# A change to a kernel

A Trainium2 kernel in Tile. Each change is traced through the code before it is run; then its result is given, and at the end why.

## The inputs

From the reference program:

~~~python
D_MODEL = 1024
BATCH = 1
SEQ = 512
DEPTH = 1
DEC_BATCH = 8
DEC_SEQ = 8
PAST_LEN = 4096
PAGE_SIZE = 128
SSM_INNER = D_MODEL
SSM_HEAD_DIM = 64
SSM_HEADS = SSM_INNER // SSM_HEAD_DIM
SSM_GROUPS = 2
SSM_STATE = 128
SSM_CONV = 4
SSM_CHUNK = 64
SSM_CONV_DIM = SSM_INNER + 2 * SSM_GROUPS * SSM_STATE
ML_HEADS = 4
ML_V_DIM = D_MODEL // ML_HEADS
ML_QK_DIM = ML_V_DIM // 2
ML_INNER = ML_HEADS * ML_V_DIM
ML_QK_WIDTH = ML_HEADS * ML_QK_DIM
ML_CHUNK = 64
MIX_WIDTH = SSM_INNER + ML_INNER
IN_WIDTH = SSM_INNER + SSM_CONV_DIM + SSM_HEADS + 2 * ML_QK_WIDTH + ML_INNER + 2 * ML_HEADS + ML_INNER
N_MEM = 256
X_HEADS = 4
X_HEAD_DIM = D_MODEL // X_HEADS
X_WIDTH = X_HEADS * X_HEAD_DIM
FFN_HIDDEN = ((8 * D_MODEL + 3 * 256 - 1) // (3 * 256)) * 256
EPS = 1e-6
kernel_name = 'hymba_ssd_mlstm_memxattn_step'
~~~

The reference program's inputs, by name, type and shape:

~~~text
x_prompt: float32 [1, 512, 1024]
x_sample: float32 [8, 8, 1024]
mem_prompt: float32 [1, 256, 1024]
state_ssm: float32 [1, 8, 16, 64, 128]
state_conv: float32 [1, 8, 3, 1536]
state_mlstm_c: float32 [1, 8, 4, 128, 256]
state_mlstm_n: float32 [1, 8, 4, 128]
state_mlstm_m: float32 [1, 8, 4]
cache_mem_k: float32 [1, 8, 256, 4, 256]
cache_mem_v: float32 [1, 8, 256, 4, 256]
g_pre_mix: float32 [1, 1024]
w_in: float32 [1, 1024, 5656]
conv_w: float32 [1, 4, 1536]
conv_b: float32 [1, 1536]
dt_bias: float32 [1, 16]
a_log: float32 [1, 16]
d_skip: float32 [1, 16]
g_ssm_out: float32 [1, 1024]
b_igate: float32 [1, 4]
b_fgate: float32 [1, 4]
g_mlstm_out: float32 [1, 1024]
w_out: float32 [1, 2048, 1024]
g_post_mix: float32 [1, 1024]
g_mem: float32 [1, 1024]
w_mem_k: float32 [1, 1024, 1024]
w_mem_v: float32 [1, 1024, 1024]
g_pre_x: float32 [1, 1024]
w_xq: float32 [1, 1024, 1024]
w_xo: float32 [1, 1024, 1024]
g_post_x: float32 [1, 1024]
g_pre_ffn: float32 [1, 1024]
w_gate: float32 [1, 1024, 2816]
w_up: float32 [1, 1024, 2816]
w_down: float32 [1, 2816, 1024]
g_post_ffn: float32 [1, 1024]
~~~

## The kernel

This version passes the check below. Parts that the changes do not touch are left out, as marked.

~~~python
from contextlib import ExitStack
import ml_dtypes
import numpy as np
import concourse.bacc as bacc
import concourse.bass as bass
import concourse.tile as tile
from concourse import mybir
from concourse.bass_utils import run_bass_kernel_spmd
F32 = mybir.dt.float32
F32R = mybir.dt.float32r
BF16 = mybir.dt.bfloat16
AF = mybir.ActivationFunctionType
ALU = mybir.AluOpType
AX = mybir.AxisListType
PSUM = bass.MemoryType.PSUM
P = 128
T = 576
TP = 512
TS = 64
NB = 8
KT = 8
EPS = 1e-6
NEG = -1e30
CHUNKS = [(0, 128), (128, 128), (256, 128), (384, 128), (512, 64)]
HALVES = [(0, 256), (256, 320)]
HCHUNKS = [CHUNKS[:2], CHUNKS[2:]]
EHALVES = [(0, 288), (288, 288)]
ECHUNKS = [[(0, 128), (128, 128), (160, 128)], [(288, 128), (416, 128), (448, 128)]]
NFFN = 22
CB = 603
CS = 515
# ... lines 32 to 41 left out
NPAR = _n
# ... lines 43 to 71 left out
def _const16():
    c = np.zeros((P, NC16), np.float32)
    s = {k: c[:, a:b] for k, (a, b) in _c16.items()}
    s["identb"][:] = np.eye(P)
    i = np.arange(P)
    s["maskp"][:] = np.where(i[:, None] <= i[None, :], 0.0, NEG)
    j = np.arange(TS)
    s["masks"][:TS] = np.where((j[:, None] // 8 == j[None, :] // 8) & (j[:, None] <= j[None, :]), 0.0, NEG)
    for k in (0, 32, 64):
        for h in range(16):
            s["sel"][k + h, h] = 1.0
    return c.astype(ml_dtypes.bfloat16)
def _rmask():
    m = np.ones((36, T), np.float32)
    m[:, [0, 128, 256, 384]] = 0.0
    m[:, 512::8] = 0.0
    return m
CUT = 512
CCUT = 128
NWARM = 24
NSS = 5
NWX = 3
TCOPT = dict(schedule_with_timeline_sim=True)
def build(nc, tc, ctx, I, O):
    V, A, G, S, TE = nc.vector, nc.scalar, nc.gpsimd, nc.sync, nc.tensor
    mm = TE.matmul
    cp = ctx.enter_context(tc.tile_pool(name="const", bufs=1))
    wp = ctx.enter_context(tc.tile_pool(name="weights", bufs=1))
    big = ctx.enter_context(tc.tile_pool(name="big", bufs=1))
    pg = ctx.enter_context(tc.tile_pool(name="pg", bufs=3, space=PSUM))
    pa = ctx.enter_context(tc.tile_pool(name="pa", bufs=3, space=PSUM))
    spb = ExitStack()
    pb = spb.enter_context(tc.tile_pool(name="pb", bufs=2, space=PSUM))
    pn = []
    dr = ctx.enter_context(tc.tile_pool(name="dr", bufs=1, space=bass.MemoryType.DRAM))
    def SL(slot, name, dt=F32, shape=(P, KT, T)):
        return big.tile(list(shape), dt, name=name, tag="s%d" % slot, bufs=1)
    def GP(name="g"):
        return pg.tile([P, 512], F32, name=name, tag="g")
    def MP(name="m"):
        return pa.tile([P, 512], F32, name=name, tag="a")
    def BP(name="b"):
        return pb.tile([P, 512], F32, name=name, tag="b")
    def B0(name):
        return pn[0].tile([P, 512], F32, name=name, tag="n0")
    def B1(name):
        return pn[0].tile([P, 512], F32, name=name, tag="n1")
    c32 = cp.tile([P, NC32], F32, name="c32")
    c16 = cp.tile([P, NC16], BF16, name="c16")
    par = cp.tile([P, NPAR], F32, name="par")
    def C32(k):
        a, b = _c32[k]
        return c32[:, a:b]
    def C16(k):
        a, b = _c16[k]
        return c16[:, a:b]
    def PAR(k, j=None, w=1):
        a, b = _cols[k]
        return par[:, a:b] if j is None else par[:, a + j:a + j + w]
    ident, identb, sel, ones = C32("ident"), C16("identb"), C16("sel"), C32("ones")
    loads = []
    def split_w(src, n=1024, cut=CUT, acc=False, pool=None, to=None, raw=None):
        if raw is None:
            raw = wp.tile([P, 1024], F32, name="raw", tag="raw", bufs=2)
        loads.append(S.dma_start(raw[:, :n], src))
        if to:
            split(*to, raw[:, :n])
            return to
        hi, lo = [(pool or wp).tile([P, 1024], F32R, name=k, tag=k, bufs=NWX if pool else 3) for k in ("whi", "wlo")]
        A.copy(hi[:, :n], raw[:, :n])
        for e, a, b in ((V, 0, cut), (G, cut, n)):
            if b > a and e is G and acc:
                A.activation(lo[:, a:b], hi[:, a:b].bitcast(F32), AF.Copy, scale=-1.0)
                G.dma_start(lo[:, a:b], src[:, a:b], accum_op=ALU.add)
            elif b > a:
                e.tensor_tensor(lo[:, a:b], raw[:, a:b], hi[:, a:b].bitcast(F32), op=ALU.subtract)
        return hi, lo
    def split(hi, lo, src, eng=None):
        A.copy(hi, src)
        (eng or V).tensor_tensor(lo, src, hi.bitcast(F32), op=ALU.subtract)
    def gemm(ps, units, xh, xl, t0, n, k0=0, k1=None, order=None):
        tiles = [(hi[:, j * P:(j + 1) * P], lo[:, j * P:(j + 1) * P]) for hi, lo, nk in units for j in range(nk)]
        order = order or range(len(tiles))
        for i, k in list(enumerate(order))[k0:k1]:
            (wh, wl), ah, al = tiles[k], xh(k, t0, n), xl(k, t0, n)
            mm(ps, wh, ah, start=i == 0, stop=False)
            mm(ps, wh, al, start=False, stop=False)
            m = mm(ps, wl, ah, start=False, stop=i == len(tiles) - 1)
        return m
    def gemm2(units, xh, xl, evac, name, halves=(0, 1), alloc=None, order=None, parts=HALVES):
        for i in halves:
            t0, n = parts[i]
            ps = (alloc or GP)(name)[:, :n]
            m = gemm(ps, units, xh, xl, t0, n, order=order)
            evac(t0, n, ps)
        return m
    def act(t):
        return lambda k, t0, n: t[:, k, t0:t0 + n]
    pows, ssq_mm, rops, rows = [], [], [], []
    def rstd_cols(ssq, chunks, name, d=1024.0, alloc=None):
        nch = len(chunks)
        ps = (alloc or BP)("ps_ss")
        for j in range(nch):
            for i, t_ in enumerate(ssq):
                ssq_mm.append(mm(ps[:, j:j + 1], t_[:, chunks[j][0]:chunks[j][0] + P], ones, start=i == 0,
                                 stop=i == len(ssq) - 1, skip_group_check=True))
        return newton(ps[:, :nch], [P, nch], name, d)
    def newton(src, shape, name, d):
        v = cp.tile(shape, F32, name=name + "_v", tag="nt_v", bufs=2)
        y = cp.tile(shape, F32, name=name + "_y", tag="nt_y", bufs=2)
        a = cp.tile(shape, F32, name=name + "_a", tag="nt_a", bufs=2)
        r = cp.tile(shape, F32, name=name + "_r")
        w = shape[1]
        V.tensor_scalar(v, src, 1.0 / d, EPS, op0=ALU.mult, op1=ALU.add)
        pows.append(G.tensor_tensor(y, v, C32("nhalf")[:shape[0], :w], op=ALU.pow))
        V.tensor_tensor(a, y, y, op=ALU.mult)
        V.scalar_tensor_tensor(a, a, -0.5, v, op0=ALU.mult, op1=ALU.mult)
        rops.append(V.scalar_tensor_tensor(r, a, 1.5, y, op0=ALU.add, op1=ALU.mult))
        return r
    def rstd_rows(rc, chunks, out, alloc=None):
        for c0 in range(0, len(chunks), 3):
            part = chunks[c0:c0 + 3]
            b = part[0][0]
            w = part[-1][0] + part[-1][1] - b
            ps = (alloc or BP)("ps_rb")
            for j, (t0, n) in enumerate(part):
                rows.append(TE.transpose(ps[:, t0 - b:t0 - b + n], rc[:n, c0 + j:c0 + j + 1].to_broadcast([n, P]),
                                         ident[:n, :n]))
            A.copy(out[:, b:b + w], ps[:, :w])
        return ps
    def new_ssq(pool, name, w=640):
        s = pool.tile([P, w], F32, name=name, tag="ssq", bufs=2)
        return s
    def add_sq(pool, ssq, src, j, w=T, eng=None, t0=0, q=None):
        if j == 0:
            A.activation(ssq[:, t0:t0 + w], src, AF.Square)
        else:
            if q is None:
                q = pool.tile([P, T if w > 320 else 320], F32, name="sq", tag="sq", bufs=2)
            a = A.activation(q[:, :w], src, AF.Square)
            return a, (eng or V).tensor_tensor(ssq[:, t0:t0 + w], ssq[:, t0:t0 + w], q[:, :w], op=ALU.add)
    def load_mem(hl, raw):
        for k in range(KT):
            A.activation(hl[:, 0, k, :], raw[:, k, :], AF.Copy, scale=PAR("g_mem", k))
            V.scalar_tensor_tensor(hl[:, 1, k, :], raw[:, k, :], PAR("g_mem", k), hl[:, 0, k, :].bitcast(F32),
                                   op0=ALU.mult, op1=ALU.subtract)
    stv = ExitStack()
    ml = stv.enter_context(tc.tile_pool(name="ml", bufs=1, reuse_waits="tile"))
    CT = ml.tile([P, 5, 104], F32, name="CT")
    cumst = ml.tile([80, T], BF16, name="cumst")
    sxst = ml.tile([68, T], BF16, name="sxst")
    mrow = ml.tile([4, TS], F32, name="mrow")
    ncum = ml.tile([P, 4, 16], F32, name="ncum")
    wend = ml.tile([P, 5, 16], F32, name="wend")
    decp = ml.tile([P, 4, 16], F32, name="decp")
    wendm = ml.tile([P, 5, 4], F32, name="wendm")
    scalem = ml.tile([P, 4, 4], F32, name="scalem")
    expnm = ml.tile([P, 4, 4], F32, name="expnm")
# ... lines 230 to 233 left out
    U, UL = act(uh), act(ul)
    rxb = ml.tile([P, T], F32, name="rxb")
    wz = ml.tile([P, 256], BF16, name="wz")
# ... lines 237 to 241 left out
    wi = [[wp.tile([P, 1024], F32R, name=k, tag=k, bufs=3) for k in ("whi", "wlo")] for _ in range(2)]
    raws = [wp.tile([P, 1024], F32, name="raw", tag="raw", bufs=2) for _ in range(2)]
# ... lines 244 to 270 left out
    sp = st.enter_context(tc.tile_pool(name="startp", bufs=1, reuse_waits="tile"))
    ssqx = sp.tile([P, 640], F32, name="ssqx")
# ... lines 273 to 294 left out
    def in_tile(i, evac, cut=CUT):
        if i < 5:
            for (t0, n), ps in zip(HALVES, ps0[i - 1]):
                if ps is None:
                    ps = GP("ps_in")[:, :n]
                    with tc.issue_after(rows[-1].ins):
                        gemm(ps, [(*w3, KT)], U, UL, t0, n)
                evac(t0, n, xs[:, 5 + i, t0:t0 + n] if i < 3 else ps)
        else:
            with tc.issue_after(pows[0].ins), tc.issue_after(rops[0].ins):
                w = split_w(I["win"][i], cut=cut, acc=True)
            gemm2([(*w, KT)], U, UL, evac, "ps_in")
    vts = ml.tile([P, 4, 258], F32, name="vts")
    ghalf = ml.tile([P, KT], F32, name="ghalf")
    V.tensor_scalar(ghalf, PAR("g_ml"), 0.5, None, op0=ALU.mult)
    stb = ExitStack()
    bcp = stb.enter_context(tc.tile_pool(name="bcp", bufs=1, reuse_waits="tile"))
    bc = bcp.tile([P, 4, T], F32, name="bc")
    cdup = bcp.tile([16, 2, TS], F32, name="cdup")
    stgp = ExitStack()
    gp_ = stgp.enter_context(tc.tile_pool(name="gates", bufs=1, reuse_waits="tile"))
    xg = gp_.tile([68, T], F32, name="xg", tag="xg")
    gb = cp.tile([P, 1], F32, name="gb")
    mcol = cp.tile([P, 1], F32, name="mcol")
# ... lines 319 to 337 left out
    cv = st.enter_context(tc.tile_pool(name="conv", bufs=1, reuse_waits="tile"))
    convo = cv.tile([P, 12, 27], F32, name="convo")
    cst = cv.tile([P, 12, NB, 3], F32, name="cst")
    S.dma_start(cst, I["convst"])
    def conv_tile(j, dst):
        cb = cv.tile([P, 604], F32, name="cb", tag="cb", bufs=2)
# ... lines 344 to 346 left out
        def ev(t0, n, ps):
            V.tensor_tensor(cb[:, 3 + t0:259 + t0], ps[:, 0:256], rxb[:, t0:t0 + 256], op=ALU.mult)
            if t0:
                V.tensor_tensor(sm[:, :, 3:11], ps[:, 256:320].rearrange("p (b t) -> p b t", t=8),
                                rxb[:, TP:T].rearrange("p (b t) -> p b t", t=8), op=ALU.mult)
# ... lines 352 to 355 left out
        ac = cv.tile([P, 604], F32, name="ac", tag="ac", bufs=2)
# ... lines 357 to 364 left out
    def qk_tile(j):
        in_tile(13 + j, lambda t0, n, ps: V.scalar_tensor_tensor(
            qk[:, j, t0:t0 + n], ps, float(P ** -0.5) if j < 4 else 1.0, rxb[:, t0:t0 + n], op0=ALU.mult, op1=ALU.mult))
# ... lines 368 to 376 left out
    def row(name, n=68, dt=F32, tag=None):
        return gp_.tile([n, T], dt, name=name, tag=tag or name)
# ... lines 379 to 469 left out
    sd = st.enter_context(tc.tile_pool(name="ssd", bufs=1, reuse_waits="tile"))
    maskp4 = C16("maskp").unsqueeze(1).to_broadcast([P, 4, P])
    states = []
    def ssd_prompt(g):
# ... lines 474 to 477 left out
        btok = sd.tile([P, 4, P], F32, name="btok", tag="btok")
# ... lines 479 to 483 left out
        cbs = sd.tile([P, 512], F32, name="cbs", tag="cbs")
        A.copy(cbs, ps)
        xdt, hs = [], [None]
        for c in range(4):
# ... lines 488 to 490 left out
            xd = sd.tile([P, 8, 64], F32, name="xdt", tag="xdt", bufs=4)
# ... lines 492 to 494 left out
            xe = sd.tile([P, 8, 64], F32, name="xe", tag="xe", bufs=1)
# ... lines 496 to 498 left out
            h = sd.tile([P, 8, 64], F32, name="hs", tag="hs", bufs=4)
# ... lines 500 to 507 left out
        for j in range(4):
# ... lines 509 to 511 left out
            for k in range(2):
# ... lines 513 to 515 left out
                lm = ml.tile([P, 512], F32, name="lm", tag="tmp", bufs=2)
# ... lines 517 to 530 left out
            ec = sd.tile([P, 384], F32, name="ec", tag="ec", bufs=1)
# ... lines 532 to 541 left out
    def stacks(pool, a, b, hb, nb=1):
        r, o = slice(32 * hb, 32 * hb + 32), slice(32 - 32 * hb, 64 - 32 * hb)
        l = slice(64, 96)
        sa_ = pool.tile([96, a.shape[-1]], F32R, name="sta", tag="sta", bufs=nb)
        sb_ = pool.tile([96, b.shape[-1]], F32R, name="stb", tag="stb", bufs=nb)
        A.copy(sa_[r, :], a[r, :])
        A.copy(sa_[o, :], a[r, :])
        V.tensor_tensor(sa_[l, :], a[r, :], sa_[r, :].bitcast(F32), op=ALU.subtract)
        A.copy(sb_[r, :], b[r, :])
        V.tensor_tensor(sb_[o, :], b[r, :], sb_[r, :].bitcast(F32), op=ALU.subtract)
        A.copy(sb_[l, :], b[r, :])
        return sa_, sb_
    st2 = ExitStack()
    sd = st2.enter_context(tc.tile_pool(name="ssds", bufs=1, side="right", reuse_waits="tile"))
    masks8 = C16("masks")[:TS, :].unsqueeze(1).to_broadcast([TS, 8, TS])
    xdts = sd.tile([TS, 16, 64], F32, name="xdts", tag="t4", bufs=3)
    xes = sd.tile([TS, 16, 64], F32, name="xes", tag="t4", bufs=3)
    btk = sd.tile([TS, 2, P], F32, name="btk")
# ... lines 560 to 571 left out
    cpad = sd.tile([P, 2, NB, 32], F32, name="cpad")
# ... lines 573 to 579 left out
    decs = sd.tile([P, 16, NB], F32, name="decs")
    psi = BP("ps_yis")
    for g in range(2):
# ... lines 583 to 588 left out
        lm = sd.tile([TS, 8, TS], F32, name="lms", tag="ts", bufs=1)
        V.tensor_tensor(lm, pb3[:TS], CT[:TS, 4, 8 * g:8 * g + 8].unsqueeze(2).to_broadcast([TS, 8, TS]), op=ALU.subtract)
        G.tensor_tensor(lm, lm, masks8, op=ALU.add)
# ... lines 592 to 599 left out
    yds = sd.tile([P, 8, TS], F32, name="yds", tag="ts", bufs=1)
# ... lines 601 to 604 left out
    ecg = sd.tile([P, 8], F32, name="ecg")
# ... lines 606 to 609 left out
    for b in range(4):
        hns = [sd.tile([P, 16, 64], F32, name="h0", tag="t4", bufs=3) for _ in range(2)]
# ... lines 612 to 619 left out
        for hb in range(2):
            bb, hn, (bst, xst) = 4 * hb + b, hns[hb], hbs[hb]
            bm = sd.tile([96, 256], F32R, name="bm", tag="bm", bufs=1)
# ... lines 623 to 630 left out
    yin = sd.tile([P, 8, 64], F32, name="yin", tag="ts", bufs=1)
# ... lines 632 to 641 left out
    zp = stv.enter_context(tc.tile_pool(name="zp", bufs=1, reuse_waits="tile"))
# ... lines 643 to 649 left out
    def gemm_tok(src, xh_, xl_, chunks, evac, acc=False, units=None):
        units = units or [split_w(src[:, i, :], acc=acc) for i in range(2)]
        for c0 in range(0, len(chunks), 2):
            ps = GP("ps_v")
            for c, (t0, n) in enumerate(chunks[c0:c0 + 2]):
# ... lines 655 to 671 left out
    def v_evac(h):
        def ev(c, ps):
            if c < 4:
                for i in range(2):
                    A.activation(vt4[:, c + i, h, 0:256], ps[:, 256 * i:256 * i + 256], AF.Copy, scale=rx[:, c + i:c + i + 1])
            else:
                A.copy(vts[:TS, h, 0:256], ps[TS:P, 0:256])
                V.tensor_tensor(vts[:TS, h, 0:256], vts[:TS, h, 0:256], ps[:TS, 0:256], op=ALU.add)
                A.activation(vts[:TS, h, 0:256], vts[:TS, h, 0:256], AF.Copy, scale=rx[:TS, 4:5])
        return ev
# ... lines 682 to 684 left out
    mp_ = st.enter_context(tc.tile_pool(name="mlp", bufs=1, reuse_waits="tile"))
    def head_norm(num, ex, n4, pool, name):
        ss = pool.tile([P, n4], F32, name="hn_ss", tag="hn_ss", bufs=2)
        jk = pool.tile([P, 256], F32, name="hn_jk", tag="hn_jk", bufs=1)
        for c in range(n4):
            A.activation(jk, num[:, c, 0:256], AF.Square, accum_out=ss[:, c:c + 1])
        d = pool.tile([P, n4], F32, name="hn_d", tag="hn_d", bufs=2)
# ... lines 692 to 695 left out
        v = pool.tile([P, n4], F32, name="hn_v", tag="hn_v", bufs=2)
        yy = pool.tile([P, n4], F32, name="hn_y", tag="hn_y", bufs=2)
        a = pool.tile([P, n4], F32, name="hn_a", tag="hn_a", bufs=2)
# ... lines 699 to 707 left out
    for h in range(4):
# ... lines 709 to 711 left out
        qs = mp_.tile([P, 384], F32, name="qs", tag="qs", bufs=2)
        A.activation(qs, psb[:, P:TP], AF.Exp)
        G.tensor_tensor(qs, qs, q[:, P:TP], op=ALU.mult)
        dm = mp_.tile([P, 512], F32, name="dm", tag="dm", bufs=2)
# ... lines 716 to 727 left out
        kw = mp_.tile([P, 4, P], F32, name="kw", tag="kw", bufs=2)
        V.tensor_tensor(kw, psk.rearrange("p (c k) -> p c k", c=4), wendm[:, 0:4, h:h + 1].to_broadcast([P, 4, P]),
                        op=ALU.mult)
        num = mp_.tile([P, 4, 257], F32, name="num", tag="num", bufs=2)
        for c in range(4):
# ... lines 733 to 739 left out
            cn = mp_.tile([P, 258], F32, name="cst_", tag="cst_", bufs=4)
# ... lines 741 to 756 left out
    ms = st2.enter_context(tc.tile_pool(name="mls", bufs=1, side="right", reuse_waits="tile"))
# ... lines 758 to 762 left out
    es = ms.tile([P, 4, TS], F32, name="es")
    A.activation(es, pb3, AF.Exp)
    masks4 = C16("masks")[:TS, :].unsqueeze(1).to_broadcast([TS, 4, TS])
    ds_ = ms.tile([TS, 4, TS], F32, name="ds_")
    V.tensor_tensor(ds_, pb3[:TS], CT[:TS, 4, 64:68].unsqueeze(2).to_broadcast([TS, 4, TS]), op=ALU.add)
    G.tensor_tensor(ds_, ds_, masks4, op=ALU.add)
# ... lines 769 to 773 left out
    qpad = ms.tile([P, 4, NB, 32], F32, name="qpad")
# ... lines 775 to 781 left out
    kws = ms.tile([TS, 4, P], F32, name="kws")
    V.tensor_tensor(kws, psk[:TS, :].rearrange("p (h k) -> p h k", h=4),
                    wendm[:TS, 4, :].unsqueeze(2).to_broadcast([TS, 4, P]), op=ALU.mult)
    for hb in range(2):
# ... lines 786 to 791 left out
        for b in range(4):
            bb = 4 * hb + b
            c0 = ms.tile([P, 4, 258], F32, name="c0", tag="t4", bufs=3)
# ... lines 795 to 798 left out
            km = ms.tile([96, 512], F32R, name="km", tag="km", bufs=1)
# ... lines 800 to 807 left out
        num = ms.tile([P, 1, 257], F32, name="nums", tag="nums", bufs=1)
        V.tensor_copy(num[:, 0, :], psn[:, 0:257])
        m4 = ms.tile([4, 4, 32], F32, name="m4t", tag="m4t", bufs=1)
# ... lines 811 to 814 left out
        ex = ms.tile([P, 1], F32, name="exs", tag="exs", bufs=2)
        A.activation(ex, psx[:, 0:1], AF.Exp, scale=-1.0)
        f = head_norm(num, ex, 1, ms, "s")
        hn = ms.tile([P, 256], F32, name="hns", tag="hns", bufs=1)
# ... lines 819 to 825 left out
    def tmp():
        return ml.tile([P, 512], F32, name="tmp", tag="tmp", bufs=2)
    def z_evac(j):
        def ev(t0, n, ps):
            t = tmp()[:, 0:n]
            V.tensor_tensor(ps, ps, rxb[:, t0:t0 + n], op=ALU.mult)
            A.activation(t, ps, AF.Tanh, scale=0.5)
            V.scalar_tensor_tensor(t, t, 1.0, ps, op0=ALU.add, op1=ALU.mult)
            yj = y[:, j, t0:t0 + n]
            V.scalar_tensor_tensor(yj, t, 0.5, yj, op0=ALU.mult, op1=ALU.mult)
            add_sq(None, ssqg[j // 4], yj, j % 4, n, t0=t0, q=t)
        return ev
    ssqg = [zp.tile([P, 640], F32, name="ssqg%d" % g) for g in range(2)]
# ... lines 839 to 842 left out
    big0 = ctx.enter_context(tc.tile_pool(name="big0", bufs=1, side="right", reuse_waits="tile"))
    def SL0(name, dt=F32R):
        return big0.tile([P, KT, T], dt, name=name, tag="s0", bufs=1)
# ... lines 846 to 848 left out
    def gn_stats(g):
        gn_rc[g] = ssqg[g], rstd_cols([ssqg[g]], CHUNKS, "rg%d" % g, 512.0, GP)
    def gn_apply(g):
        rb, rc = gn_rc[g]
        rb = rb[:, 0:T]
        rstd_rows(rc, CHUNKS, rb, GP)
        for j in range(4 * g, 4 * g + 4):
            V.scalar_tensor_tensor(y[:, j, :], y[:, j, :], PAR("g_ssm", j), rb, op0=ALU.mult, op1=ALU.mult)
            split(mixs_h[:, j, :], mixs_l[:, j, :], y[:, j, :])
    mixm_h = SL(3, "mixm_h", F32R)
    mixm_l = SL(4, "mixm_l", F32R)
    ogs = ml.tile([P, KT, TS], F32, name="ogs")
    def og_evac(j):
        def ev(t0, n, ps):
            t = tmp()[:, 0:n]
            V.tensor_tensor(t, ps, rxb[:, t0:t0 + n], op=ALU.mult)
            A.activation(t, t, AF.Tanh, scale=0.5)
            hm = qk[:, 4 * (j % 2) + j // 2, t0:t0 + 256]
            V.scalar_tensor_tensor(hm, t[:, 0:256], 1.0, hm, op0=ALU.add, op1=ALU.mult)
            if t0:
                G.tensor_copy(ogs[:, j, :], t[:, 256:320])
        return ev
    GN = {0: lambda: gn_stats(0), 1: lambda: gn_stats(1), 2: lambda: gn_apply(0), 4: lambda: gn_apply(1)}
    for j in range(8):
        in_tile(29 + j, og_evac(j))
        if j in GN:
            GN[j]()
    for j in range(8):
        hm = qk[:, 4 * (j % 2) + j // 2, 0:TP]
        A.activation(mixm_h[:, j, 0:TP], hm, AF.Copy, scale=ghalf[:, j:j + 1])
        V.scalar_tensor_tensor(mixm_l[:, j, 0:TP], hm, ghalf[:, j:j + 1], mixm_h[:, j, 0:TP].bitcast(F32),
                               op0=ALU.mult, op1=ALU.subtract)
    o4 = ogs.rearrange("p (h d) t -> p h d t", d=2)
    for d in range(2):
        V.scalar_tensor_tensor(o4[:, :, d], o4[:, :, d], 1.0, qk[:, 4 * d:4 * d + 4, TP:T], op0=ALU.add, op1=ALU.mult)
    V.tensor_tensor(ogs, ogs, ghalf.unsqueeze(2).to_broadcast([P, KT, TS]), op=ALU.mult)
    split(mixm_h[:, :, TP:T], mixm_l[:, :, TP:T], ogs)
    stv.close()
    ph = ctx.enter_context(tc.tile_pool(name="rows", bufs=1, reuse_waits="tile"))
    spb.close()
    pn.append(ctx.enter_context(tc.tile_pool(name="pn", bufs=1, space=PSUM, reuse_waits="tile")))
    def ssq_tile(name):
        ssq = ph.tile([P, 640], F32, name=name, tag="ssq", bufs=2)
        G.memset(ssq[:, T:640], 1.0)
        return ssq
    def post_rstd(i, ssq, rb, name):
        return rstd_rows(rstd_cols([ssq], HCHUNKS[i], name, alloc=B0), HCHUNKS[i], rb, B0)
    def post_add(i, f, x, rb, js=range(8), pool=True):
        t0, n = HALVES[i]
        c = slice(t0, t0 + n)
        for j in js:
            e = G if pool and j % 3 == 1 else V
            e.tensor_tensor(f[:, j, c], f[:, j, c], rb[:, c], op=ALU.mult)
            e.tensor_tensor(x[:, j, c], x[:, j, c], f[:, j, c], op=ALU.add)
    def pre_parts(i, x, h_, l_, gain, js=range(8)):
        t0, n = HALVES[i]
        c = slice(t0, t0 + n)
        for j in js:
            A.activation(h_[:, j, c], x[:, j, c], AF.Copy, scale=PAR(gain, j))
            V.scalar_tensor_tensor(l_[:, j, c], x[:, j, c], PAR(gain, j), h_[:, j, c].bitcast(F32),
                                   op0=ALU.mult, op1=ALU.subtract)
    def pre_sums(i, x, ssq, js=range(8)):
        t0, n = HALVES[i]
        for j in js:
            add_sq(ph, ssq, x[:, j, t0:t0 + n], j, n, t0=t0)
    def pre_stats(i, x, ssq, rb, name):
        pre_sums(i, x, ssq)
        rc = rstd_cols([ssq], HCHUNKS[i], name, alloc=B1)
        rstd_rows(rc, HCHUNKS[i], rb, B1)
        return rc
    def rb_tile(name):
        return ph.tile([P, T], F32, name=name, tag="rb", bufs=2)
    recent = {}
    def weights(key, src, n=1024, pool=None, cut=CUT, acc=False):
        for kept in recent.values():
            for k, w in kept:
                if k == key:
                    return w
        kept = recent.setdefault(pool, [])
        kept.append((key, split_w(src, n, cut, acc, pool)))
        if len(kept) > (NWX if pool else 3):
            kept.pop(0)
        return kept[-1][1]
    f = SL(5, "f_mix")
    st = ExitStack()
    at = st.enter_context(tc.tile_pool(name="attn", bufs=1, reuse_waits="tile"))
    PRE = [("g", 0), ("u", 0), ("g", 1), ("u", 1), ("g", 2), ("u", 2)]
    pre = dr.tile([P, len(PRE), 1024], F32, name="pre")
    evs, ahead = [], []
    def presplit(n):
        while ahead:
            n_, t_ = ahead.pop(0)
            h_ = at.tile([P, 1024], F32R, name="preh", tag="prh", bufs=1)
            with tc.issue_after(evs[-1].ins):
                A.copy(h_, t_)
            V.tensor_tensor(t_, t_, h_.bitcast(F32), op=ALU.subtract)
            G.dma_start(pre[:, n_, :], t_)
        for _ in range(n):
            n_ = turns.pop(0)
            k, j = PRE[n_]
            t_ = at.tile([P, 1024], F32, name="prel", tag=("pr", "prl", "mv")[n_ % 3], bufs=1)
            G.dma_start(t_, I["wgate" if k == "g" else "wup"][j])
            ahead.append((n_, t_))
    turns = list(range(len(PRE)))
    memh = at.tile([P, 2, KT, 256], F32R, name="memhl")
    memraw = SL(1, "memraw", F32, (P, KT, 256))
    rmem_b = at.tile([P, 256], F32, name="rmem_b")
    ssqm, ssq = ssq_tile("ssqm"), ssq_tile("ssqo")
    for j in range(8):
        gemm2([(*split_w(I["wout"][j, 0], cut=1024), KT)], act(mixs_h), act(mixs_l),
              lambda t0, n, ps: evs.append(A.copy(f[:, j, t0:t0 + n], ps)), "ps_o1")
        presplit(j < len(PRE))
        if j > 3:
            k2 = slice(2 * j - 8, 2 * j - 6)
            with tc.issue_after(loads[-1].ins):
                S.dma_start(memraw[:, k2, :], I["memT"][:, k2, :])
    def memory(ks):
        for k in ks:
            A.activation(memh[:, 0, k, :], memraw[:, k, :], AF.Copy, scale=PAR("g_mem", k))
            V.scalar_tensor_tensor(memh[:, 1, k, :], memraw[:, k, :], PAR("g_mem", k), memh[:, 0, k, :].bitcast(F32),
                                   op0=ALU.mult, op1=ALU.subtract)
            add_sq(ph, ssqm, memraw[:, k, :], k, 256)
    rmem = {}
    def memory_norm():
        rmem[0] = rstd_cols([ssqm], CHUNKS[:2], "rmem", alloc=B1)
        rstd_rows(rmem[0], CHUNKS[:2], rmem_b, B1)
    def o2_evac(j):
        def ev(t0, n, ps):
            fj = f[:, j, t0:t0 + n]
            V.tensor_tensor(fj, fj, ps, op=ALU.add)
            add_sq(ph, ssq, fj, j, n, t0=t0)
            evs.append(A.activation(fj, fj, AF.Copy, scale=PAR("g_pmix", j)))
        return ev
    def out2(j, i):
        return gemm2([(*weights(("o", j), I["wout"][j, 1], cut=1024), KT)], act(mixm_h), act(mixm_l), o2_evac(j), "ps_o2", [i])
    x = SL(1, "x1")
    S.dma_start(x[:, 0:4, :], I["xT"][:, 0:4, :])
    S.dma_start(x[:, 4:8, :], I["xT"][:, 4:8, :])
    u2h = SL(3, "u2h", F32R)
    u2l = SL(4, "u2l", F32R)
    rb, rb2 = rb_tile("po_rb"), rb_tile("p2_rb")
    ssq2 = ssq_tile("ssq2")
    wmh, wml = SL0("wmh").rearrange("p k t -> p (k t)"), SL(2, "wml", F32R).rearrange("p k t -> p (k t)")
    wm = [(wmh[:, 1024 * i:1024 * i + 1024], wml[:, 1024 * i:1024 * i + 1024]) for i in range(4)]
    def wm_split(i):
        split_w(I["wmk"][6 + i] if i < 2 else I["wmv"][3][:, i - 2, :], to=wm[i])
    def chain2(i, js):
        for j in js:
            post_add(i, f, x, rb, [j], False)
            pre_parts(i, x, u2h, u2l, "g_prex", [j])
    for j in range(4):
        out2(j, 1)
        out2(j, 0)
        memory(range(2 * j, 2 * j + 2))
        wm_split(j)
    memory_norm()
    for j in range(4, 8):
        out2(j, 1)
    m = out2(7, 0)
    with tc.issue_after(m.ins):
        rc = rstd_cols([ssq], HCHUNKS[1], "po1", alloc=B0)
    m = out2(6, 0)
    with tc.issue_after(m.ins):
        rstd_rows(rc, HCHUNKS[1], rb, B0)
    chain2(1, range(0, 4))
    out2(5, 0)
    chain2(1, range(4, 8))
    out2(4, 0)
    rc2 = {}
    s5 = SL(5, "kva", F32, (P, 4608))
    def mem_act(i):
        return lambda k, t0, n: memh[:, i, k, t0:t0 + n]
    def mem_key(h, ws=None):
        mk = at.tile([P, 2, 2, 256], F32R, name="mk", tag="mk", bufs=1)
        mo = at.tile([P, 2, 256], F32, name="mko", tag="mo", bufs=2)
        for kk in range(2):
            ps = GP("ps_mk")[:, 0:256]
            m = gemm(ps, [(*(ws[kk] if ws else split_w(I["wmk"][2 * h + kk])), KT)], mem_act(0), mem_act(1), 0, 256)
            V.tensor_tensor(mo[:, kk, :], ps, rmem_b, op=ALU.mult)
            split(mk[:, 0, kk, :], mk[:, 1, kk, :], mo[:, kk, :], None if ws else G)
        S.dma_start(O["mk"][:, 2 * h:2 * h + 2, :], mo)
        return (mk, m) if ws else mk
    def mem_value(h, ws=None):
        mv = at.tile([P, 2, 2, 256], F32R, name="mv", tag="mv", bufs=1)
        mo = at.tile([P, 2, 256], F32, name="mvo", tag="mo", bufs=2)
        def ev(_, ps):
            for c in range(2):
                A.activation(mo[:, c, :], ps[:, c * 256:(c + 1) * 256], AF.Copy, scale=rmem[0][:, c:c + 1])
            split(mv[:, 0], mv[:, 1], mo)
            S.dma_start(O["mv"][:, :, h * 256:(h + 1) * 256], mo)
        m = gemm_tok(I["wmv"][h], mem_act(0), mem_act(1), CHUNKS[:2], ev, units=ws)
        return (mv, m) if ws else mv
    qh = SL0("qh")
    ql = SL(2, "ql", F32R)
    qsm = at.tile([P, 8, TS], F32, name="qsm")
    def xq(j, i):
        return gemm2([(*weights(("xq", j), I["wxq"][j], cut=1024 if i else CUT), KT)], act(u2h), act(u2l), q_evac(j), "ps_xq", [i])
    def q_evac(j):
        def ev(t0, n, ps):
            c = slice(t0, t0 + 256)
            A.copy(qh[:, j, c], ps[:, 0:256])
            V.tensor_tensor(ql[:, j, c], ps[:, 0:256], qh[:, j, c].bitcast(F32), op=ALU.subtract)
            if t0:
                A.copy(qsm[:, j, :], ps[:, 256:320])
        return ev
    oh, ol = qh, ql
    scol = at.tile([P, 4], F32, name="scol")
    nscol = at.tile([P, 4], F32, name="nscol")
    def score_cols(i):
        V.tensor_scalar(scol[:, 2 * i:2 * i + 2], rc2[i][:, 0:2], 1.0 / 16.0, None, op0=ALU.mult)
        V.tensor_scalar(nscol[:, 2 * i:2 * i + 2], rc2[i][:, 0:2], -1.0 / 16.0, None, op0=ALU.mult)
    def attn_scores(h, mk):
        pr = at.tile([P, 4, 256], F32, name="pr", tag="pr", bufs=1)
        mx = at.tile([P, 4], F32, name="mx", tag="mx", bufs=2)
        sm = at.tile([P, 4], F32, name="sm", tag="sm", bufs=2)
# ... lines 1064 to 1085 left out
    def attn_values(h, pr, mv):
        prh = at.tile([P, 2, 512], F32R, name="prh", tag="prh", bufs=1)
        prl = at.tile([P, 2, 512], F32R, name="prl", tag="prl", bufs=1)
# ... lines 1089 to 1104 left out
    def cached(src):
        t_ = kv[turn[0] % len(kv)].rearrange("p (h m) -> p h m", h=4)
        turn[0] += 1
        S.dma_start(t_, src)
        return t_
    def pick(dst, hb, src, lhs, name):
        for pair in range(2):
            ps = (B0, B1)[pair](name)
            for b2 in range(2):
                b = 2 * pair + b2
                o = ps[:, 256 * b2:256 * b2 + 256]
                for d in range(2):
                    t_ = cached(src[4 * hb + b, :, d])
                    for h in range(4):
                        mm(o[32 * h:32 * h + 32, :], lhs(h, d), t_[:, h, :], start=d == 0, stop=d == 1,
                           skip_group_check=True)
            for b2 in range(2):
# ... lines 1122 to 1127 left out
    def attn_samples_k(hb):
        pr, pt = s5[:, 3072 + 256 * hb:3328 + 256 * hb], s5[:, 3584 + 256 * hb:3840 + 256 * hb]
        pick(pr, hb, I["kc"], lambda h, d: qsm[:, 2 * h + d, 32 * hb:32 * hb + 32], "ps_sa")
        mx = at.tile([P, 1], F32, name="mxs")
        sm = at.tile([P, 1], F32, name="sms")
# ... lines 1133 to 1141 left out
    def attn_samples_v(hb):
        pt, ot = s5[:, 3584 + 256 * hb:3840 + 256 * hb], s5[:, 4096 + 256 * hb:4352 + 256 * hb]
        tt = slice(TP + 32 * hb, TP + 32 * hb + 32)
        pick(ot, hb, I["vc"], lambda h, m: pt[:, m * P + 32 * h:m * P + 32 * h + 32], "ps_os")
        pst = (B0, B1)[hb]("ps_ots")
        for dv in range(2):
            TE.transpose(pst[:, dv * P:(dv + 1) * P], ot[:, dv * P:(dv + 1) * P], ident)
        p4 = pst[:, 0:256].rearrange("p (d h t) -> p h d t", d=2, h=4)
        oh4 = oh[:, :, tt].rearrange("p (h d) t -> p h d t", d=2)
        ol4 = ol[:, :, tt].rearrange("p (h d) t -> p h d t", d=2)
        A.copy(oh4, p4)
        V.tensor_tensor(ol4, p4, oh4.bitcast(F32), op=ALU.subtract)
# ... lines 1154 to 1199 left out
    bx = ctx.enter_context(tc.tile_pool(name="bx", bufs=1, reuse_waits="tile"))
    wxs = ExitStack()
    wx = wxs.enter_context(tc.tile_pool(name="wx", bufs=1, reuse_waits="tile"))
    f = SL(4, "f_xo")
    ssq = ssq_tile("ssqxo")
    def xo(j, i, pool=None):
        t0, n = EHALVES[i]
        ps, w = GP("ps_xo")[:, :n], weights(("xo", j), I["wxo"][j], pool=pool, cut=1024)
        def step(k0, k1):
            m = gemm(ps, [(*w, KT)], act(oh), act(ol), t0, n, k0, k1, [2, 3, 4, 5, 6, 7, 0, 1])
            if k1 < KT:
                return m
            add_sq(ph, ssq, ps, j if i == 0 else XO1.index(j), n, t0=t0)
            return m, A.activation(f[:, j, t0:t0 + n], ps, AF.Copy, scale=PAR("g_postx", j))
        return step
# ... lines 1215 to 1218 left out
    x_d = dr.tile([P, KT, T], F32, name="x_d")
    ct = bx.tile([P, 2, 288], F32, name="ct")
    w3 = bx.tile([P, 4, 1024], F32R, name="w3", tag="b5")
    E = [slice(t0, t0 + n) for t0, n in EHALVES]
    for j in range(8):
        xo(j, 0, wx if 3 < j < 7 else None)(0, KT)
    plan = []
    def at_(p, fn, *a):
        plan.append((p, len(plan), lambda: fn(*a)))
    W, B = {}, {}
    def load(key, src):
        W[key] = wp.tile([P, 1024], F32, name="raw", tag="raw", bufs=2)
        S.dma_start(W[key], src)
    def cast(key, src, low, pool=None):
        hi, lo = [(pool or wp).tile([P, 1024], F32R, name=k, tag=k, bufs=NWX if pool else 3) for k in ("whi", "wlo")]
        A.copy(hi, W[key])
        if low is None:
            A.activation(lo, W[key], AF.Copy, scale=-1.0)
            G.dma_start(lo, src, accum_op=ALU.add)
        else:
            G.dma_start(lo, pre[:, low, :])
        W[key] = hi, lo
    def cast3(u):
        A.copy(w3[:, 2 * u, :], W["gu"[u], 3])
    def low3(u):
        hi, lo = w3[:, 2 * u, :], w3[:, 2 * u + 1, :]
        V.tensor_tensor(lo, W["gu"[u], 3], hi.bitcast(F32), op=ALU.subtract)
        W["gu"[u], 3] = hi, lo
    def product(key, bank, i, k, xh, xl, order=None):
        t0, n = EHALVES[i]
        if k == 0:
            B[key, i] = bank[0]("ps_" + bank[1])[:, :n]
        gemm(B[key, i], [(*W[key], KT)], act(xh), act(xl), t0, n, k, k + 1, order)
    R = {}
    def root_sums(name, ssq, i, alloc):
        ps = alloc("ps_ss")
        for c, (t0, _) in enumerate(ECHUNKS[i]):
            mm(ps[:, c:c + 1], ssq[:, t0:t0 + P], ones, start=True, stop=True, skip_group_check=True)
        v, y, a = [cp.tile([P, 3], F32, name=name + k, tag="nt" + k, bufs=2) for k in ("_v", "_y", "_a")]
        V.tensor_scalar(v, ps[:, :3], 1.0 / 1024.0, EPS, op0=ALU.mult, op1=ALU.add)
        G.tensor_tensor(y, v, C32("nhalf")[:, :3], op=ALU.pow)
        R[name] = v, y, a
    def root_step(name):
        v, y, a = R[name]
        r = cp.tile([P, 3], F32, name=name + "_r")
        V.tensor_tensor(a, y, y, op=ALU.mult)
        V.scalar_tensor_tensor(a, a, -0.5, v, op0=ALU.mult, op1=ALU.mult)
        V.scalar_tensor_tensor(r, a, 1.5, y, op0=ALU.add, op1=ALU.mult)
        R[name] = r
    def root_rows(name, i, alloc):
        ps = alloc("ps_rb")
        for c, (t0, n) in enumerate(ECHUNKS[i]):
            b = t0 - EHALVES[i][0]
            TE.transpose(ps[:, b:b + n], R[name][:, c:c + 1].to_broadcast([P, P]), ident)
        R[name] = ps
    def root_copy(name, i, out):
        A.copy(out[:, E[i]], R[name][:, :288])
    def norm(name, ssq, i, out, alloc, p, d):
        at_(p, root_sums, name, ssq, i, alloc)
        at_(p + 0.4, root_step, name)
        at_(d, root_rows, name, i, alloc)
        at_(d + 0.2, root_copy, name, i, out)
    def resid(i, q):
        o, c = f[:, 2 * q:2 * q + 2, E[i]], x[:, 2 * q:2 * q + 2, E[i]]
        V.tensor_tensor(o, o, rb[:, E[i]].unsqueeze(1).to_broadcast([P, 2, 288]), op=ALU.mult)
        V.tensor_tensor(c, c, o, op=ALU.add)
        A.activation(o, c, AF.Square)
    def fold(i, q):
        if q < 4:
            V.tensor_tensor(f[:, 0:2, E[i]], f[:, 0:2, E[i]], f[:, 2 * q:2 * q + 2, E[i]], op=ALU.add)
        else:
            V.tensor_tensor(ssq3[:, E[i]], f[:, 0, E[i]], f[:, 1, E[i]], op=ALU.add)
    def normed(i, j):
        c = E[i]
        V.scalar_tensor_tensor(f[:, j, c], x[:, j, c], PAR("g_preffn", j), rb3[:, c], op0=ALU.mult, op1=ALU.mult)
        A.copy(u3h[:, j, c], f[:, j, c])
    def low(i, j):
        V.tensor_tensor(u3l[:, j, E[i]], f[:, j, E[i]], u3h[:, j, E[i]].bitcast(F32), op=ALU.subtract)
    def input_norms(i, b):
        for q, p in enumerate((0, 0.45, 0.9, 1.58)):
            at_(b + p, resid, i, q)
        for q, p in ((1, 1.35), (2, 2.03), (3, 2.25), (4, 2.5)):
            at_(b + p, fold, i, q)
    def input_parts(i, b):
        for j in range(KT):
            at_(b + 0.3 * j, normed, i, j)
            at_(b + 0.3 * j + 0.35, low, i, j)
    XO1 = [2, 3, 4, 5, 6, 7, 0, 1]
    def xo_evac(n_, j):
        ps = B[("xo", j), 1]
        q = ph.tile([P, 320], F32, name="sq", tag="sq", bufs=2)[:, :288]
        A.activation(q if n_ else ssq[:, E[1]], ps, AF.Square)
        A.activation(f[:, j, E[1]], ps, AF.Copy, scale=PAR("g_postx", j))
        if n_:
            at_q[n_] = q
    def xo_add(n_):
        V.tensor_tensor(ssq[:, E[1]], ssq[:, E[1]], at_q[n_], op=ALU.add)
    at_q = {}
    for n_, j in enumerate(XO1):
        for k in range(KT):
            at_(n_ + k / 8, product, ("xo", j), (GP, "xo"), 1, k, oh, ol, [2, 3, 4, 5, 6, 7, 0, 1])
        at_(n_ + 1.02, xo_evac, n_, j)
        if n_:
            at_(n_ + 1.3, xo_add, n_)
        if j > 1:
            W["xo", j] = weights(("xo", j), None)
    norm("px0", ssq, 0, rb, B0, 0.49, 1.37)
    input_norms(0, 1.62)
# ... lines 1327 to 1333 left out
    H = []
    def silu(j, i):
        A.activation(ct[:, (j + i) % 2, :], B[("g", j), i], AF.Silu)
    def times(j, i):
        V.tensor_tensor(ct[:, (j + i) % 2, :], ct[:, (j + i) % 2, :], B[("u", j), i], op=ALU.mult)
    def hidden(j, i):
        if not H:
            H.extend((SL0("hh0"), SL(2, "hl0", F32R)))
        split(H[0][:, j, E[i]], H[1][:, j, E[i]], ct[:, (j + i) % 2, :])
    def half_tile(*ms):
        p, n = ms[0][0], len(ms)
        for k in range(KT):
            for m, (_, u, j, i) in enumerate(ms):
                at_(p + (n * k + m) / 8, product, ("gu"[u], j), ((GP, "g"), (MP, "u"))[u], i, k, u3h, u3l)
    def gated(p, j, i, q=0):
        at_(p + 0.03, silu, j, i)
        at_(max(p + 0.23, q), times, j, i)
        at_(max(p + 0.35, q + 0.12), hidden, j, i)
# ... lines 1352 to 1355 left out
    for p, u, j in ((18, 1, 0), (19, 0, 3), (20, 1, 3), (21, 1, 1), (22, 0, 2), (23, 1, 2)):
        half_tile((p, u, j, 1))
        if u:
            gated(p + 1, j, 1)
    order = [(("g", 3), 0.2), (("u", 3), 0.6), (("xo", 0), 2.6), (("xo", 1), 3.6), (("g", 0), 4.6), (("u", 0), 5.6),
             (("g", 1), 6.65), (("u", 1), 7.6), (("g", 2), 8.9), (("u", 2), 10.2)]
    for n_, (key, p) in enumerate(order):
        src = I[{"xo": "wxo", "g": "wgate", "u": "wup"}[key[0]]][key[1]]
        at_(order[n_ - 2][1] + 0.01 if n_ > 1 else -1, load, key, src)
        if key[1] == 3:
            at_(p, cast3, n_)
            at_((0.55, 1.05)[n_], low3, n_)
        else:
            at_(p, cast, key, src, PRE.index(key) if key in PRE else None, wx if key in (("g", 0), ("u", 0), ("g", 1)) else None)
    (B11, B12), (B21, B22) = [[f[:, 4 * k:4 * k + 4, c] for c in E] for k in range(2)]
    def minus(out, a, b):
        V.tensor_tensor(out, a, b, op=ALU.subtract)
    blocks = {}
    def parts(n_):
        k = 5 if n_ < 3 else 1
        if k not in blocks:
            blocks[k] = bx.tile([P, 16, 288], F32R, name="b5", tag="b5") if k == 5 else SL(1, "b1", F32R, (P, 16, 288))
        return [blocks[k][:, 4 * m:4 * m + 4, :] for m in ((2, 3), (0, 1), (0, 1), (2, 3))[n_ - 1]]
    def high(n_, src):
        A.copy(parts(n_)[0], src)
    def lows(n_, src):
        hi, lo = parts(n_)
        V.tensor_tensor(lo, src, hi.bitcast(F32), op=ALU.subtract)
    b11, b21, b22 = [[t_[:, 4 * k:4 * k + 4, c] for t_ in (u3h, u3l)] for k, c in ((0, E[0]), (1, E[0]), (1, E[1]))]
    for p, out, a, b in ((17.1, B11, B12, B11), (17.5, B12, B22, B12), (17.95, B22, B22, B11), (18.4, B21, B21, B22)):
        at_(p, minus, out, a, b)
# ... lines 1387 to 1389 left out
    def gates(j):
        return [[gt[:, 4 * (j // 2 % 2) + 2 * a + i, :] for i in range(2)] for a in range(2)]
    LA, LB = slice(0, 512), slice(512, 1024)
    def K3(t_):
        return t_.rearrange("p (k c) -> p k c", c=P)
    class Pair:
        def __init__(s, j, up, hh, hl):
            s.j, s.up, s.hh, s.hl = j, up, hh, hl
            s.src = I["wup" if up else "wgate"]
            s.r1 = wp.tile([P, 1024], F32, name="raw", tag="raw", bufs=2)
            S.dma_start(s.r1, s.src[j])
        def load(s):
            s.h4, s.ls = [t_[:, 0:4, 288 + P * s.up:416 + P * s.up] for t_ in (u3h, u3l)]
            s.r2 = fp.tile([P, 1024], F32, name="rawx", tag="rawx", bufs=2)
            S.dma_start(s.r2, s.src[s.j + 1])
            s.l1 = fp.tile([P, 1024], F32R, name="wacc", tag="wacc", bufs=2)
            s.low(s.l1, s.r1, s.j)
        def low(s, out, raw, j, c=slice(0, 1024)):
            if ("gu"[s.up], j) in PRE:
                G.dma_start(out, pre[:, PRE.index(("gu"[s.up], j)), c])
            else:
                A.activation(out, raw, AF.Copy, scale=-1.0)
                G.dma_start(out, s.src[j, :, c], accum_op=ALU.add)
        def high1(s):
            s.h1 = wp.tile([P, 1024], F32R, name="whi", tag="whi", bufs=3)
            A.copy(s.h1, s.r1)
        def sums(s):
            V.tensor_tensor(sw[:, LB], s.r2[:, LA], s.r2[:, LB], op=ALU.add)
            V.tensor_tensor(sw[:, LA], sw[:, LB], s.r1[:, LA], op=ALU.subtract)
        def parts2(s):
            s.h2, s.l2 = [wp.tile([P, 1024], F32R, name=k, tag=k, bufs=3) for k in ("whi", "wlo")]
            split(s.h2, s.l2, sw)
        def diffs(s):
            V.tensor_tensor(s.r2[:, LA], s.r1[:, LA], s.r2[:, LA], op=ALU.subtract)
            V.tensor_tensor(s.r1[:, LB], s.r1[:, LB], sw[:, LA], op=ALU.subtract)
        def place3(s):
            s.h3, s.l3 = [wp.tile([P, 1024], F32R, name=k, tag=k, bufs=3) for k in ("whi", "wlo")]
            s.low(s.l3[:, LA], s.r2[:, LB], s.j + 1, LB)
        def parts3(s):
            A.copy(s.h3, s.r2)
            V.tensor_tensor(s.ls, K3(s.r2[:, LA]), K3(s.h3[:, LA]).bitcast(F32), op=ALU.subtract)
        def parts4(s):
            split(s.h4, K3(s.l3[:, LB]), K3(s.r1[:, LB]))
        def factor(s, w):
            if w == 6:
                return s.h4, K3(s.l3[:, LB])
            t_ = [getattr(s, k + "123"[w // 2]) for k in "hl"]
            c = LB if w % 2 else LA
            return K3(t_[0][:, c]), s.ls if w == 4 else K3(t_[1][:, LA if w == 5 else c])
        def prepare(s):
            for step in (s.load, s.place3, s.high1, s.sums, s.parts2, s.diffs, s.parts3, s.parts4):
                step()
        def bank(s):
            return (MP if s.up else GP)("ps_u" if s.up else "ps_g")[:, :288]
        def mul(s, ps, w, b, start=True):
            fh, fl = s.factor(w)
            for k in range(4):
                wh, wl = fh[:, k, :], fl[:, k, :]
                mm(ps, wh, b[0][:, k, :], start=start and k == 0, stop=False, skip_group_check=True)
                mm(ps, wh, b[1][:, k, :], start=False, stop=False, skip_group_check=True)
                m = mm(ps, wl, b[0][:, k, :], start=False, stop=k == 3, skip_group_check=True)
            return m
        def done(s, a, i, ps, more=None):
# ... lines 1453 to 1458 left out
            if more is not None:
                t_ = ct[:, 1, :]
                V.tensor_tensor(t_, ps, more, op=ALU.add)
                ps = t_
            V.tensor_tensor(g, g, ps, op=ALU.mult)
            k = (s.j + a) % 8
            split(s.hh[:, k, E[i]], s.hl[:, k, E[i]], g)
        def early(s):
            s.x, y = s.bank(), s.bank()
            s.mul(s.x, 0, b11)
            c = cc[:, 0:288]
            A.copy(c, s.x)
            s.mul(y, 1, b21)
            s.done(0, 0, y, c)
        def mid(s):
            s.mul(s.x, 2, parts(2), False)
            s.c2, c3 = ct[:, 0, :], cc[:, 288:576]
            s.ev2 = A.copy(s.c2, s.x)
            s.z = s.bank()
            s.mul(s.z, 3, parts(1))
            s.mul(s.x, 4, parts(3), False)
            s.ev3 = A.copy(c3, s.x)
            s.done(1, 1, s.z, c3)
        def late(s):
            s.mul(s.x, 5, parts(4), False)
            s.done(1, 0, s.x)
            s.mul(s.z, 6, b22, False)
            s.done(0, 1, s.z, s.c2)
# ... lines 1487 to 1500 left out
    def down_part(c, nk, j, i, ps, w, k0, k1):
        t0, n = HALVES[i]
        return gemm(ps, [(*w, nk)], act(hh), act(hl), t0, n, k0, k1)
    def down_chunk(c, nk, order, last, w_of, evac):
        ps, n1 = {}, nk - 2
        def get(j, i):
            if (j, i) not in ps:
                ps[j, i] = (GP if len(ps) < 3 or len(ps) % 2 else MP)("ps_dn")[:, :HALVES[i][1]]
            return ps[j, i]
        for n_, (j, i) in enumerate(order[:3]):
# ... lines 1511 to 1517 left out
    def ev_first(n_, j, i, ps, m):
        t0, n = HALVES[i]
        A.copy(f2[:, j, t0:t0 + n], ps)
    def ev_add(n_, j, i, ps, m):
        t0, n = HALVES[i]
        V.tensor_tensor(f2[:, j, t0:t0 + n], f2[:, j, t0:t0 + n], ps, op=ALU.add)
# ... lines 1524 to 1533 left out
    with tc.manual_schedule(engines={TE.engine, A.engine, V.engine, G.engine, S.engine}):
# ... lines 1535 to 1538 left out
        fp = ctx.enter_context(tc.tile_pool(name="ffn", bufs=1, reuse_waits="tile"))
        gt = fp.tile([P, 8, 288], F32, name="gt")
        sw = fp.tile([P, 1024], F32, name="sw")
# ... lines 1542 to 1556 left out
    wdl = bx.tile([P, 16, 288], F32R, name="wdl", tag="b5").rearrange("p a b -> p (a b)").rearrange("p (j c) -> p j c", c=768)
# ... lines 1558 to 1561 left out
    def w_of(j):
        if j not in kept:
            src = I["wdown"][j, :, 2048:2816]
            raw = fp.tile([P, 1024], F32, name="rawx", tag="rawx", bufs=2) if j % 2 else None
            kept[j] = split_w(src, 768, 768, raw=raw, to=None if j > 5 else (wdh[:, j, :], wdl[:, j, :]))
        return kept[j]
    def down_evac(n_, j, i, ps, m):
        t0, n = HALVES[i]
        fj = f2[:, j, t0:t0 + n]
        V.tensor_tensor(fj, fj, ps, op=ALU.add)
        e = add_sq(ph, ssqf, fj, n_, n, t0=t0)
        A.activation(fj, fj, AF.Copy, scale=PAR("g_postffn", j))
        return e
# ... lines 1575 to 1577 left out
    def final0():
        def rows(src, c, d, ps):
            for j in range(4):
                m = TE.transpose(ps[:, j * P:(j + 1) * P], src[:, 4 * d + j, c * P:(c + 1) * P], ident)
            return ps.rearrange("p (j k) -> p j k", j=4), m
        parts = [(c, d) for c in range(2) for d in range(2)]
        xr = [wp.tile([P, 2, 4, P], F32, name="raw", tag="raw", bufs=2) for _ in range(2)]
        xt = [xr[i // 2][:, i % 2] for i in range(4)]
        def put(i):
            A.copy(xt[i], rows(x2, *parts[i], (B1 if i == 3 else GP)("ps_xt"))[0])
# ... lines 1588 to 1619 left out
def _units(w, kt):
    k, m = w.shape
    return np.ascontiguousarray(w.reshape(kt, P, m // P, P).transpose(2, 1, 0, 3).reshape(m // P, P, kt * P))
def _quarters(w):
    return np.ascontiguousarray(w.reshape(2, 4, P, 4, 256).transpose(3, 2, 0, 1, 4).reshape(4, P, 2, 1024))
def _feat(x):
    n = x.shape[0]
    return np.ascontiguousarray(x.T.reshape(KT, P, n).transpose(1, 0, 2))
def pack(inp):
# ... lines 1629 to 1662 left out
    out["wxq"] = _units(i["w_xq"][0], KT)
    out["wxo"] = _units(i["w_xo"][0], KT)
    out["wgate"] = _units(i["w_gate"][0], KT)
    out["wup"] = _units(i["w_up"][0], KT)
    out["wdown"] = _units(i["w_down"][0], NFFN)
    cs = i["state_conv"][0].reshape(NB, 3, 12, P)[:, :, order]
# ... lines 1669 to 1679 left out
OUTS = {"y0": (2, P, KT, P), "y1": (P, KT, 320), "mk": (P, KT, 256), "mv": (P, 2, 1024), "ssmp": (P, 1024), "ssms": (NB, P, 1024),
# ... lines 1681 to 1697 left out
def kernel(**inputs):
    arrays = pack(inputs)
    nc = bacc.Bacc("TRN2", target_bir_lowering=False, num_devices=1)
    I = {k: nc.dram_tensor(k, v.shape, mybir.dt.from_np(v.dtype), kind="ExternalInput").ap() for k, v in arrays.items()}
    O = {k: nc.dram_tensor("o_" + k, s, F32, kind="ExternalOutput").ap() for k, s in OUTS.items()}
    with tile.TileContext(nc, **TCOPT) as tc:
        with ExitStack() as ctx:
            build(nc, tc, ctx, I, O)
    r = run_bass_kernel_spmd(nc, [arrays], core_ids=[0])
    return unpack({k: r.results[0]["o_" + k] for k in OUTS})
~~~

## The check

Each version is built for the chip and then run in the instruction-level simulator with its race detector on. The run must end, and the outputs must be finite and agree with the reference within bounds. A version can fail by a data race, a semaphore race, a deadlock, NaN or inf, wrong values, a read of memory that it has not written, or a refusal by the build. The simulator fills memory that was never written with NaN and refuses most reads of bytes that still belong to an earlier tile. Tile gives a tile its slot at its first write; tiles of one tag take their slots in the order in which the code first writes them, while other ready work may be reordered; a deadlock over slots is found when the kernel is built.

## Change 1, to the kernel above

~~~diff
--- before.py
+++ after.py
@@ -932,7 +932,7 @@
     f = SL(5, "f_mix")
     st = ExitStack()
     at = st.enter_context(tc.tile_pool(name="attn", bufs=1, reuse_waits="tile"))
-    PRE = [("g", 0), ("u", 0), ("g", 1), ("u", 1), ("g", 2), ("u", 2)]
+    PRE = [("xo", 0), ("xo", 1), ("g", 0), ("u", 0), ("g", 1), ("u", 1), ("g", 2), ("u", 2)]
     pre = dr.tile([P, len(PRE), 1024], F32, name="pre")
     evs, ahead = [], []
     def presplit(n):
@@ -947,7 +947,7 @@
             n_ = turns.pop(0)
             k, j = PRE[n_]
             t_ = at.tile([P, 1024], F32, name="prel", tag=("pr", "prl", "mv")[n_ % 3], bufs=1)
-            G.dma_start(t_, I["wgate" if k == "g" else "wup"][j])
+            G.dma_start(t_, I[{"xo": "wxo", "g": "wgate", "u": "wup"}[k]][j])
             ahead.append((n_, t_))
     turns = list(range(len(PRE)))
     memh = at.tile([P, 2, KT, 256], F32R, name="memhl")
@@ -957,7 +957,7 @@
     for j in range(8):
         gemm2([(*split_w(I["wout"][j, 0], cut=1024), KT)], act(mixs_h), act(mixs_l),
               lambda t0, n, ps: evs.append(A.copy(f[:, j, t0:t0 + n], ps)), "ps_o1")
-        presplit(j < len(PRE))
+        presplit(min(len(turns), 1 if j else 2))
         if j > 3:
             k2 = slice(2 * j - 8, 2 * j - 6)
             with tc.issue_after(loads[-1].ins):
~~~

### Trace

1. Diff in order.
 - `PRE` goes from 6 to 8 entries: ("xo",0) and ("xo",1) take indices 0 and 1, and the gate/up keys move to 2..7. `pre` in the DRAM pool becomes [128, 8, 1024] F32.
 - The load in `presplit` picks `wxo`, `wgate` or `wup` by key and writes `t_` under tag pr, prl or mv by `n_ % 3`.
 - The `wout` loop passes `min(len(turns), 1 if j else 2)` in place of `j < len(PRE)`.
 - Not in the diff but altered: `PRE.index(key) if key in PRE else None` now yields 0 and 1 for the two xo casts.

2. Do all eight entries get split and stored before the loop ends? `turns` starts as 0..7.
 - j=0: `ahead` is empty; 0 and 1 are loaded.
 - j=1: 0 and 1 are split and stored; 2 is loaded.
 - j=4: 4 is split; 5 is loaded.
 - j=6: 6 is split; 7 is loaded, and `turns` is empty.
 - j=7: `while ahead` splits 7, and the count is min(0,1)=0.
 No pop hits an empty list, and every slice of `pre` is written.

3. Can the two loads at j=0 share a slot? Index 0 takes pr, 1 takes prl and 2 takes mv, each with bufs=1. Index 3 takes pr at j=2, after `G.dma_start(pre[:, 0, :], t_)` was written at j=1. Index 4 takes prl at j=3 and index 7 takes prl at j=6, after 4 was stored at j=5. Each new tile follows its predecessor's last reader in code and on the G queue, so the slot wait points backward.

4. At j=1 two `preh` tiles use tag prh, bufs=1. The second `A.copy(h_, t_)` waits for the first `V.tensor_tensor(t_, t_, h_...)`. That subtract needs only the first copy and the first load. Both copies are held by `issue_after(evs[-1].ins)`, an ACT copy already traced that does not depend on them. There is no cycle.

5. Later users of these tags are `mk`/`mv` tiles, `pr`, `prh` and `prl` in the attention helpers, all called after this loop. `prel` is 4096 bytes per partition, `mv` is 2·2·256·4 = 4096, `pr` 4·256·4 = 4096 and `prl` 2·512·4 = 4096. No slot grows. The last split moves one trip later, still inside the loop. The interior of `attn_scores` and `attn_values` is partly left out; their printed allocations fit.

6. Is the new source shaped right? `_units(w_xo, KT)` gives [8, 128, 1024], so `I["wxo"][0]` and `[1]` are [128,1024], matching `t_`. `pre` holds 8·128·4096 bytes = 4 MiB in DRAM, which costs no SBUF.

7. Do the readers keep pairing key with slice? `cast` gets low=0 for ("xo",0), 1 for ("xo",1), 2 for ("g",0). Could low=0 be taken as false? The test is `if low is None`, so 0 goes to `G.dma_start(lo, pre[:, low, :])`. `Pair.low` uses `PRE.index` on the key, and membership of gate/up keys has not changed. Any use of `PRE` in the omitted lines cannot be judged.

8. Are the xo values the same? Before, `lo` = -raw written as F32R, then `src` accumulated: raw minus rounded raw. Now `pre` holds `t_ - h_`, with `h_` an F32R `A.copy` of the same weights, and `hi` is again `A.copy(hi, W[key])`. The residuals agree. The F32 to F32R transfer is a cast, which the Trainium skill's DMA page permits only from GpSimd; it is issued on G, as required.

9. Ordering inside the manual schedule: the first writer of `lo` is now a G DMA rather than an ACT instruction. Can G block on work that needs G? The wp units kept from the first half are xo 2, 3 and 7. The cast of xo 0 sits at 2.6 and replaces unit 2, last read before 1.0. The cast of xo 1 sits at 3.6 and replaces unit 3, last read before 2.0. The products using the new pairs start at 6 and 7. PE work awaited by G is already ahead in the plan, and its own inputs precede it.

10. Raw slots: the removed `A.activation(lo, W[key], ...)` was one reader of `raw`. `A.copy(hi, W[key])` remains and gates the next load, planned at 2.61. The RAW dependency from the stores into `pre` to the DMA reads matters, because the DMA page says that a shared queue does not order them; `pre` is a pool tile whose accesses are tracked, so the read waits for the store's semaphore.

11. Neighbours on G: two more loads and stores sit in the `wout` loop, and the two late accumulate DMAs become plain ones. `loads[-1]`, which anchors the `memraw` transfers, is untouched since `presplit` appends nothing to it.

12. Weighing: no fault follows from the printed lines. The riskiest new access is the read of `pre[:, 0, :]` into the xo low part, closed by the store traced at j=1 and by `if low is None`. The remaining doubt is timeline scheduling and hidden uses of `PRE`. The forecast is a pass.

Verdict before the run: it passes the check (chance of passing: 90 in 100).

### Result

The version passed the check. It also gave the right result on a Trainium2 chip.

## Why change 1 passed

A near version produced NaN or inf:

~~~text
NonfiniteError: pre_4907 has 131072 nan elements, 100%
~~~

From that version to this one:

~~~diff
--- before.py
+++ after.py
@@ -958,5 +958,5 @@
         gemm2([(*split_w(I["wout"][j, 0], cut=1024), KT)], act(mixs_h), act(mixs_l),
               lambda t0, n, ps: evs.append(A.copy(f[:, j, t0:t0 + n], ps)), "ps_o1")
-        presplit(j < len(PRE))
+        presplit(min(len(turns), 1 if j else 2))
         if j > 3:
             k2 = slice(2 * j - 8, 2 * j - 6)
~~~

With eight `PRE` entries and eight trips, one load per trip leaves no trip for the last split. `presplit` splits and stores only what an earlier call put in `ahead`, so a tile loaded at j=7 would never reach `pre`. `presplit(min(len(turns), 1 if j else 2))` loads entries 0 and 1 at j=0, then one per trip, and loads entry 7 at j=6. The call at j=7 pops nothing from `turns`, but its `while ahead` loop runs `G.dma_start(pre[:, n_, :], t_)` for entry 7.

The near version keeps `presplit(j < len(PRE))`. That is true on all eight trips, so entry 7, ("u", 2), is loaded at j=7 and left in `ahead`. The message reports 131072 NaN elements, 100%, in a `pre` access. That is 128 × 1024, one whole slice. That it is slice 7 follows from the code, since the message gives no index. `cast` reads slices through `PRE.index`.

With six entries the old call was safe: the last load came at j=5 and its split at j=6. The deciding rule, that a load needs a later call to be stored, comes from the code. The NaN fill of unwritten memory is the checker's.

The trace in hindsight. Step 2 decided it: it ran the queue to j=7 and saw entry 7 stored with a count of 0.

Step 3 is false in "index 7 takes prl at j=6, after 4 was stored at j=5". Entry 4 is loaded at j=3 and stored at j=4, as step 2 itself has it. The conclusion stands, with a wider margin. Step 5 is also wrong to list the `mk` tiles among the later users of these tags: they take tag `mk`, which `presplit` never uses. Its finding that no slot grows is unaffected.

The other recounts hold: 4096 bytes per tile, 4 MiB for `pre`, kept units 2, 3 and 7, and the next load at 2.61. Steps 5 and 7 left the interiors of `attn_scores` and `attn_values` and any unseen use of `PRE` open. The pass settles these, and the scheduling doubt, for the simulator. The chip run separately gave the right result.

To carry over. When entries are added to a list served by a load-now, store-on-the-next-call helper inside a fixed loop, run the last trips by hand and confirm that a later call stores the last loaded entry.
